# A change to a kernel

A Trainium2 kernel in raw Bass. Each change is traced through the code before it is run; then its result is given, and at the end why.

## The inputs

From the reference program:

~~~python
D_MODEL = 1024
BATCH = 1
SEQ = 256
DEPTH = 2
GRID_W = 64
CTX_LEN = 256
N_MIXERS = 2
N_HEADS = 16
N_KV_HEADS = 4
HEAD_DIM = D_MODEL // N_HEADS
GROUP = N_HEADS // N_KV_HEADS
Q_DIM = N_HEADS * HEAD_DIM
KV_DIM = N_KV_HEADS * HEAD_DIM
WINDOW = 128
BLOCK = 128
ROPE_THETA = 10000.0
ROPE_QUARTER = HEAD_DIM // 4
CONV_WIDTH = 3
D_FF = 2816
N_MOD = 9
RMS_EPS = 1e-6
NEG_INF = -1e30
HALF_STEP = 0.5
GROUP_WIDTH = 256
MIX_WIDTH = 4 * GROUP_WIDTH
Q_BLOCK = 128
EPS = 1e-6
A_HEADS = 4
A_HEAD_DIM = 64
IDX_HEADS = 8
IDX_DIM = 32
TOPK_MAX = 256
REL_BUCKETS = 32
REL_MAX_DIST = 128
B_HEADS = 4
B_KEY_DIM = 32
B_VAL_DIM = 64
B_GATE_RANK = 16
B_GATE_TAU = 16.0
B_CHUNK = 64
C_CHANNELS = 256
C_KERNEL = 31
D_HEADS = 4
D_Q_RANK = 256
D_KV_RANK = 128
D_NOPE = 64
D_ROPE = 32
D_V = 64
D_QK = D_NOPE + D_ROPE
IN_WIDTH = sum(IN_WIDTHS)
_drawn_inputs = setup_inputs
def setup_inputs(seed=0):
    out = dict(first_inputs(seed))
    for name, value in second_inputs(seed + 1).items():
        if name != "x":
            out[name + "_2"] = value
    return out
def setup_inputs(seed=0):
    import zlib
    import numpy as np
    out = dict(_drawn_inputs(seed))
    spreads = {}
    factors = {'attn_sink': 8.0,
     'a_q_norm_2': 8.0,
     'a_k_norm_2': 8.0,
     'b_gate_bias_2': 3.088,
     'b_out_norm_2': 3.081,
     'd_qa_norm_2': 8.0,
     'd_kva_norm_2': 4.753,
     'd_q_norm_2': 8.0,
     'd_k_norm_2': 8.0,
     'rel_bias_2': 2.851}
    for name, (base, spread) in spreads.items():
        noise = np.random.default_rng([zlib.crc32(name.encode()), seed]).standard_normal(out[name].shape)
        drawn = base * np.exp(spread * noise) if base else spread * noise
        out[name] = __import__('jax').numpy.asarray(drawn.astype(out[name].dtype))
    for name, factor in factors.items():
        out[name] = (out[name] * factor).astype(out[name].dtype)
    return out
~~~

## The kernel

This version passes the check below. Parts that the changes do not touch are left out, as marked.

~~~python
from contextlib import ExitStack
import numpy as np
import concourse.bass as bass
from concourse import mybir
F32 = mybir.dt.float32
F32R = mybir.dt.float32r
U32 = mybir.dt.uint32
ACT = mybir.ActivationFunctionType
ALU = mybir.AluOpType
AXX = mybir.AxisListType.X
P = 128
D = 1024
DC = D // P
T = 256
TT = T // P
DFF = 2816
FC = DFF // P
RING = 4
# ... lines 19 to 23 left out
C_A, C_G = 0, 2
B_Q, B_K, B_V, B_G, B_R = 4, 5, 6, 8, 9
D_Q, D_KV, D_PE = 11, 13, 14
A_Q, A_K, A_V, I_Q, I_K, I_W = 15, 17, 19, 21, 23, 24
N_IN = 25
# ... lines 29 to 31 left out
LEVELS = 6
# ... lines 33 to 113 left out
VEC = {}
# ... lines 115 to 124 left out
def build(nc, xin, wst, cvec, vecs, ctabs, attabs, mixtabs, bup, relb, onehot, out):
    es = ExitStack()
    with es:
        def sb(name, shape, dt=F32, ctx=es):
            return ctx.enter_context(nc.sbuf_tensor(name, shape, dt))
        sems = {}
        def S(name):
            if name not in sems:
# ... lines 133 to 138 stand in the diff
        gt = sb("gt", [P, 2, 2 * T])
        ut = sb("ut", [P, 2, 2 * T])
        sq = sb("sq", [P, 2, 2 * T])
        modb = sb("modb", [4, 512])
        rt = sb("rt", [P, 2 * T])
        rstd = sb("rstd", [P, 2 * T])
# ... lines 145 to 148 left out
        MOD = sb("MOD", [P, 2, NMOD * DC, 2])
        CA = sb("CA", [P, 2, 3, DC, 2])
        CG = sb("CG", [P, 2, 3, DC, 2])
        epsc = sb("epsc", [P, 1])
        zc = sb("zc", [P, 1])
        stepper = sb("stepper", [P, 4])
        ones, ident, bones64, ones96, permW, permD = (tabs[:, P * i:P * (i + 1)] for i in range(6))
# ... lines 156 to 159 left out
        esel = tabs[:, 6 * P + 3 * T:]
# ... lines 161 to 190 left out
        with ExitStack() as c1:
            AK = sb("AK", [P, 2, 2 * T], F32, c1)
            AV = sb("AV", [P, 2, 2 * T], F32, c1)
            AQ = sb("AQ", [P, DC, T], F32, c1)
# ... lines 195 to 203 left out
        with ExitStack() as c1:
            Z = sb("Z", [P, N_IN, T], F32, c1)
            mtab = sb("mtab", [P, mixtabs.shape[1]], F32, c1)
            sqm = sb("sqm", [P, 8, T], F32, c1)
            rm = sb("rm", [P, 8 * T], F32, c1)
            cnf = sb("cnf", [P, 3, T], F32, c1)
            cn_hi = sb("cn_hi", [P, 3, T], F32R, c1)
            cn_lo = sb("cn_lo", [P, 3, T], F32R, c1)
            with ExitStack() as c2:
                OB = sb("OB", [P, 2, T], F32, c2)
                G1, G2 = OB[:, 0, :], OB[:, 1, :]
                EB = sb("EB", [P, LEVELS + 2, T], F32, c2)
                QP = sb("QP", [P, LEVELS + 1, T], F32, c2)
                KP = sb("KP", [P, LEVELS + 1, T], F32, c2)
# ... lines 218 to 229 stand in the diff
                PR = lambda k: sqm[:, 4:8, :] if k % 2 else DV
                PTm = sb("PTm", [P, TT, 4, T], F32, c2)
                am = sb("am", [P, 2, 16], F32, c2)
        CD, SD, scanm = (mtab[:, T * i:T * (i + 1)] for i in range(3))
        levm = mtab[:, 3 * T:(3 + LEVELS + 1) * T].rearrange("p (l k) -> p l k", l=LEVELS + 1)
        bandW = atab[:, 0:4 * T].rearrange("p (b k) -> p b k", b=2)
# ... lines 236 to 239 left out
        ps = es.enter_context(nc.psum_tensor("ps", [P, 8, 512], F32))
        def unit(b, i, step=4):
            return b + step * i, b % 4, 16 * (b // 4 + 1) + 4 * step * i
        def split_hi(act, b, i=0, step=4):
            if isinstance(i, int) and b + step * i >= UNITS:
                return
            u, s, landed = unit(b, i, step)
            act.wait_ge(S(f"raw_landed{s}"), landed)
            act.activation(w_hi[:, s, :], raw[:, s, :], ACT.Copy).then_inc(S("hi_ready"), 1)
        def split_lo(dve, b, i=0, step=4):
# ... lines 250 to 253 left out
            dve.tensor_tensor(w_lo[:, s, :], raw[:, s, :], w_hi[:, s, :],
                              ALU.subtract).then_inc(S("lo_ready"), 1)
        def tile(pe, s, k, psum, hi, lo, start, stop):
            wh, wl = w_hi[:, s, P * k:P * (k + 1)], w_lo[:, s, P * k:P * (k + 1)]
            pe.matmul(psum, wh, hi, start=start, stop=False)
            pe.matmul(psum, wh, lo, start=False, stop=False)
            return pe.matmul(psum, wl, hi, start=False, stop=stop)
        def mod_unit(pe, b, i, step, q, m):
# ... lines 262 to 264 left out
            pe.wait_ge(S("lo_ready"), u + 1)
# ... lines 266 to 269 left out
            mm.then_inc(S("unit_done"), 1)
        def mod_evacuate(act, done, l, m, col):
            act.wait_ge(S("unit_done"), done)
            act.wait_ge(S("mod_stored"), 16 * m + 1)
            act.activation(modb[:, :], ps[0:4, 6, :], ACT.Copy).then_inc(S("mod_evac"), 1)
# ... lines 275 to 286 left out
        def mod_finish(dve, l):
# ... lines 288 to 295 left out
            for part in range(3):
                for v in range(2):
# ... lines 298 to 301 left out
                    ins = dve.scalar_tensor_tensor(CG[:, l, part, :, v], MOD[:, l, m + 2 * DC:m + 3 * DC, v],
                                                   1.0 if part == 1 else 0.5, vec[:, g + DC:g + 2 * DC],
                                                   ALU.mult, ALU.mult)
            ins.then_inc(S("coef_ready"), 1)
            dve.wait_ge(S("coef_ready"), l + 1)
        def in_unit(pe, b, i, bank, N, step=4, h=None, hi=h_hi, lo=h_lo):
            u, s, _ = unit(b, i, step)
            pe.wait_ge(S("lo_ready"), u + 1)
# ... lines 310 to 313 left out
            mm.then_inc(S("unit_done"), 1)
        def wait_y(eng, c, t):
            if t < DC - 1:
                eng.wait_ge(S("y_done"), (DC - 1) * (c["out"] - 1) + t + 1)
            else:
                eng.wait_ge(S("unit_done"), c["unit"])
# ... lines 320 to 344 left out
        def _(pe):
# ... lines 346 to 368 left out
            def out_pe(c, kind, follower):
# ... lines 370 to 394 left out
                if kind not in ("gu", "gu_mod"):
                    pe.wait_ge(S("gated"), c["hid"])
# ... lines 397 to 407 left out
            def conv_pe(c):
                N, b = c["N"], c["unit"]
                for n in range(DC):
                    if n >= 2:
                        pe.wait_ge(S("gated"), c["hid"] + n - 1)
# ... lines 413 to 420 left out
            def attn_pe(c):
# ... lines 422 to 427 left out
                for n in range(10):
                    src = AK[:, n, 0:T] if n < 2 else AQ[:, n - 2, :]
# ... lines 430 to 451 left out
                def values(n):
                    cc, hf = n // 4, n // 2 % 2
                    pe.wait_ge(S("w_pt"), n + 1)
                    if hf == 0 and cc >= 2:
                        pe.wait_ge(S("gated"), c["hid"] + cc - 1)
# ... lines 457 to 473 left out
            def mix_pe(c):
                b, l = c["unit"], c["l"]
                def need(name, per, k):
                    pe.wait_ge(S(name), per * l + k)
                for n in range(N_IN):
# ... lines 479 to 481 left out
                    if n == B_G + 2:
                        need("m_evac", N_IN, B_G + 1)
                        pe.matmul(ps[:, 4, 0:T], bupt[:, l, :], Z[0:16, B_G, :], start=True, stop=True).then_inc(S("b_gate"), 1)
# ... lines 485 to 489 left out
                    elif n == D_KV + 3:
# ... lines 491 to 493 left out
                        pe.matmul(ps[:, 6, T:2 * T], ones, sqm[:, 2, :], start=True, stop=True).then_inc(S("m_ss1"), 1)
                    elif n == A_K + 4:
                        need("m_sqa", 1, 1)
                        need("b_g", 1, 1)
                        need("b_vb", 2, 1)
                        for m in range(2):
                            mm = pe.matmul(ps[:, 4 + m, :], bones64,
# ... lines 501 to 515 stand in the diff
                    if n == 0:
                        need("b_vb", 2, 2)
                        need("i_w", 1, 1)
                    if n >= 2:
# ... lines 520 to 525 stand in the diff
                    for h in range(4):
                        r = slice(32 * h, 32 * h + 32)
                        for t in range(TT):
                            kk = KP[r, v, P * t:P * (t + 1)] if v < LEVELS else Z[r, B_K, P * t:P * (t + 1)]
                            qq = QP[r, v, P * t:P * (t + 1)] if v < LEVELS else Z[r, B_Q, P * t:P * (t + 1)]
# ... lines 531 to 539 stand in the diff
                            mm = pe.matmul(ps[:, 6, 0:T], ones, sqm[:, n, :], start=(n == 0), stop=(n == 1))
                        mm.then_inc(S("m_ssc"), 1)
                        need("m_rta", 1, 1)
                        for k in range(3):
                            r = slice(64 * (k % 2), 64 * (k % 2) + 64)
                            mm = pe.matmul(ps[:, (7, 4, 5)[k], 0:2 * P], kdT[r, k // 2, :], VB[r, k // 2, :],
# ... lines 546 to 549 left out
                for h in range(4):
                    for t in range(TT):
                        r = slice(64 * (h % 2), 64 * (h % 2) + 64)
                        pe.matmul(ps[r, 4, T * (h // 2) + P * t:T * (h // 2) + P * (t + 1)],
                                  VB[:, t, 64 * h:64 * h + 64], AT[:, h, P * t:P * (t + 1)], start=True, stop=True)
                for m in range(2):
                    for k in range(1, 4):
# ... lines 557 to 592 stand in the diff
                    for h in range(4):
                        mm = pe.transpose(ps[:, 4 + t, P * h:P * (h + 1)], DV[:, h, P * t:P * (t + 1)], ident)
                mm.then_inc(S("d_vt"), 1)
                for m in range(2):
                    for t in range(TT):
                        mm = pe.transpose(ps[:, 7, P * (2 * t + m):P * (2 * t + m + 1)], Z[:, A_V + m, P * t:P * (t + 1)],
                                          ident)
                mm.then_inc(S("a_vt"), 1)
                def scores(k):
                    qb = k % TT
# ... lines 603 to 609 stand in the diff
                        else:
                            r = slice(64 * (h % 2), 64 * (h % 2) + 64)
                            g, qq, kk = pair_slot(h), Z[r, A_Q + h // 2, :], Z[r, A_K + h // 2, :]
                        mm = pe.matmul(ps[:, 4 * (k % 2) + g // 2, T * (g % 2):T * (g % 2) + kc],
                                       qq[:, P * qb:P * (qb + 1)], kk[:, 0:kc], start=True, stop=True)
                    mm.then_inc(S("s_s"), 1)
# ... lines 616 to 623 left out
                def values(k):
                    qb = k % TT
                    need("s_pt", 4, k + 1)
                    for h in range(4):
                        r = slice(64 * (h % 2), 64 * (h % 2) + 64)
                        for t in range(qb + 1):
                            vv, g = (VT[:, t, h, 64:128], h) if k < TT else (VA[:, t, h // 2, r], pair_slot(h))
                            mm = pe.matmul(ps[r, 6 + k // TT, T * (h // 2) + P * qb:T * (h // 2) + P * (qb + 1)], vv,
# ... lines 632 to 637 stand in the diff
                turn(0)
                scores(2)
                turn(1)
                values(0)
                scores(3)
                turn(2)
# ... lines 644 to 675 left out
        def _(act):
            def root(c, N, scale):
                act.wait_ge(S("ss_done"), DC * (c["norm"] + 1))
                act.activation(rt[:, 0:N], ps[:, 4, 0:N], ACT.Sqrt, bias=epsc[:, 0:1],
                               scale=scale).then_inc(S("rt_ready"), 1)
            def square(c, N, n, src):
                if DC * c["norm"] + n - 1 > 0:
                    act.wait_ge(S("ss_done"), DC * c["norm"] + n - 1)
                act.activation(sq[:, n % 2, 0:N], src, ACT.Square).then_inc(S("sq_ready"), 1)
# ... lines 685 to 691 left out
            def pre_act(c):
# ... lines 693 to 697 left out
                for t in range(DC):
                    act.wait_ge(S("tn_ready"), c["h"] + t + 1)
                    for v, r in halves(N):
                        a, s = coef(c["coef"], t, v)
                        ins = act.activation(hf[:, t, r], tn[:, t, r], ACT.Identity, bias=s, scale=a)
                    ins.then_inc(S("hf_ready"), 1)
            def pre2_act(c):
                for t in range(DC):
# ... lines 706 to 711 left out
                    act.activation(h_hi[:, t, 0:T], xT[:, t, 0:T], ACT.Identity, scale=a).then_inc(S("h_hi_ready"), 1)
                root(c, T, 1.0 / D)
            def gu_act(c):
                N, b = c["N"], c["unit"]
                with act.Fori(0, FC // 2) as i:
                    for j in range(2):
# ... lines 718 to 720 left out
                        else:
                            act.wait_ge(S("unit_done"), b + 2 * j + 1 + 4 * i)
# ... lines 723 to 725 left out
            def gu_mod_act(c):
                N, b = c["N"], c["unit"]
                with act.Fori(0, FC // 2) as i:
                    for j in range(2):
                        split_hi(act, b + 4 * j + 2, i, 8)
                        act.wait_ge(S("unit_done"), b + 4 * j + 1 + 8 * i)
# ... lines 732 to 759 left out
            def conv_act(c):
                b = c["unit"]
                for n in range(DC):
# ... lines 763 to 765 left out
                    act.wait_ge(S("unit_done"), first + (3 if n < MOD_CONV else 2))
                    if n >= 2:
                        act.wait_ge(S("cu_ready"), n - 1)
                    act.activation(gt[:, n % 2, :], ps[:, 3 * (n % 2) + 1, :], ACT.Copy).then_inc(S("cg_ready"), 1)
# ... lines 770 to 772 left out
                    if n >= 2:
                        act.wait_ge(S("gated"), c["hid"] + n - 1)
                    w = VEC["convw"] + DC + n
                    act.activation(cy[:, n % 2, :, :], cu[:, n % 2, :, 1:T + 1], ACT.Copy,
                                   scale=vec[:, w:w + 1]).then_inc(S("cy_ready"), 1)
# ... lines 778 to 783 left out
            def attn_act(c):
                b = c["unit"]
                act.wait_ge(S("unit_done"), b)
                act.dma_start(atab[:, :], attabs).then_inc(S("atab_loaded"), 16)
                for n in range(12):
                    split_hi(act, b + n + 2)
                    act.wait_ge(S("unit_done"), b + n + 1)
                    dst = AK[:, n, :] if n < 2 else AV[:, n - 2, :] if n < 4 else AQ[:, n - 4, :]
                    act.activation(dst, ps[:, n % 4, 0:2 * T if n < 4 else T], ACT.Copy).then_inc(S("w_evac"), 1)
                act.wait_ge(S("w_vt"), 1)
                for n in range(2):
                    act.activation(VV[:, :, P * n:P * (n + 1)],
                                   ps[:, 5 + n, :].rearrange("p (t v) -> p t v", t=4), ACT.Copy).then_inc(S("w_vv"), 1)
                def pt(n):
# ... lines 798 to 801 left out
                    act.activation(PTw[:, hf, :, P * qb:P * (qb + 1)],
                                   ps[:, 2 + n % 2, :].rearrange("p (t q) -> p t q", t=4), ACT.Copy).then_inc(S("w_pt"), 1)
                for n in range(32):
# ... lines 805 to 811 left out
                    act.activation(aw[:, n % 2, 3:4], vec[:, sk:sk + 1], ACT.Exp,
                                   bias=aw[:, n % 2, 1:2]).then_inc(S("w_e"), 1)
# ... lines 814 to 816 left out
            def mix_act(c):
                b, l = c["unit"], c["l"]
                def need(name, per, k):
                    act.wait_ge(S(name), per * l + k)
                act.wait_ge(S("unit_done"), b)
                act.dma_start(mtab[:, :], mixtabs).then_inc(S("mtab_loaded"), 16)
                for n in range(N_IN):
                    split_hi(act, b + n + 2)
                    if n >= 6:
# ... lines 826 to 828 left out
                        for q in range(first, first + PER_CHUNK if n < N_IN - 1 else 2 * KTAPS):
                            need("c_tap", 2 * KTAPS, max(q - 3, 2))
                            act.activation(tap(q), hp[:, q % 2, q // 2:q // 2 + T], ACT.Copy,
                                           scale=vec[:, VEC[f"cw{l}"] + q:VEC[f"cw{l}"] + q + 1]).then_inc(S("c_prod"), 1)
                    if n == C_G + 2:
                        need("m_evac", N_IN, C_G + 2)
                        act.activation(Z[:, C_G:C_G + 2, :], Z[:, C_G:C_G + 2, :], ACT.Sigmoid).then_inc(S("c_sig"), 1)
                    elif n == 11:
                        need("b_vt", 1, 1)
                        act.activation(VB[:, :, :].rearrange("p a t -> p (a t)"), ps[:, 5, :], ACT.Copy).then_inc(S("b_vb"), 1)
                    elif n == 12:
# ... lines 840 to 842 left out
                        act.activation(G2, G2, ACT.Exp, scale=-1.0).then_inc(S("b_a"), 1)
                    elif n == 13:
                        need("b_a", 3, 2)
                        act.activation(G2, G2, ACT.Ln, bias=1.0).then_inc(S("b_a"), 1)
                    elif n == 15:
                        need("m_evac", N_IN, D_KV + 1)
                        act.activation(sqm[:, 0:3, :], Z[:, D_Q:D_Q + 3, :], ACT.Square).then_inc(S("m_sq1"), 1)
                    elif n == 16:
                        need("b_e", 1, 1)
                        act.activation(EB[:, :, :], EB[:, :, :], ACT.Exp, scale=1 / 16).then_inc(S("b_p"), 1)
                    elif n == 18:
                        need("m_ss1", 1, 1)
                        act.activation(rm[:, 0:T], ps[:, 6, 0:T], ACT.Sqrt, bias=epsc[:, 0:1], scale=1 / 256)
                        act.activation(rm[:, T:2 * T], ps[:, 6, T:2 * T], ACT.Sqrt, bias=epsc[:, 0:1],
                                       scale=1 / 128).then_inc(S("m_rt"), 1)
                    elif n == 20:
                        need("m_evac", N_IN, A_K + 2)
                        act.activation(sqm[:, 4:8, :], Z[:, A_Q:A_Q + 4, :], ACT.Square).then_inc(S("m_sqa"), 1)
                    elif n == 23:
# ... lines 862 to 867 stand in the diff
                need("b_kt", 1, 1)
                act.activation(kdT[:, :, :].rearrange("p a t -> p (a t)"), ps[:, 6, 0:2 * P], ACT.Copy).then_inc(S("b_vb"), 1)
                for n in range(16):
                    kc = P * (n // 8 + 1)
                    need("i_s", 16, n + 1)
                    if n >= 2:
                        need("i_a", 16, n - 1)
                    act.activation(RI(n)[:, 0:kc], ps[:, 6 + n % 2, 0:kc], ACT.Relu, scale=32 ** -0.5).then_inc(S("i_r"), 1)
                need("c_tap", 2 * KTAPS, 2 * KTAPS)
                act.activation(sqm[:, 0:2, :], hc[:, :, :], ACT.Square).then_inc(S("m_sqc"), 1)
                need("m_ssc", 1, 1)
                act.activation(rm[:, 6 * T:7 * T], ps[:, 6, 0:T], ACT.Sqrt, bias=epsc[:, 0:1],
# ... lines 880 to 907 stand in the diff
                                   ACT.Copy).then_inc(S("d_vt2"), 1)
                need("a_vt", 1, 1)
                act.activation(VA[:, :, :, :].rearrange("p t a v -> p (t a v)"), ps[:, 7, :], ACT.Copy).then_inc(S("a_vt2"), 1)
                def exponentials(k):
                    kc = P * (k % TT + 1)
                    m = am[:, k % 2, :]
                    need("s_nm", 4, k + 1)
                    for h in range(4):
                        ins = act.activation(PR(k)[:, h, 0:kc], LG(k)[:, h, 0:kc], ACT.Exp, bias=m[:, 4 + h:5 + h],
                                             accum_out=m[:, 8 + h:9 + h])
                    ins.then_inc(S("s_e"), 1)
                def turned(k):
# ... lines 920 to 923 left out
                    for t in range(qb + 1):
                        ins = act.activation(PTm[:, t, :, P * qb:P * (qb + 1)],
                                             ps[:, 2 + t, :].rearrange("p (h q) -> p h q", h=4), ACT.Copy)
                    ins.then_inc(S("s_pt"), 1)
# ... lines 928 to 943 left out
            act.activation(cs[:, :, 0:2], cv[:, :, :], ACT.Copy).then_inc(S("cs_ready"), 1)
            act.wait_ge(S("bias_rows"), 1)
            act.activation(sqb[:, :, :], ps[:, 1:5, 0:384], ACT.Copy).then_inc(S("bias_copied"), 1)
# ... lines 947 to 974 left out
        def _(dve):
            def recip(c, N):
                dve.wait_ge(S("rt_ready"), c["norm"] + 1)
                dve.reciprocal(rstd[:, 0:N], rt[:, 0:N]).then_inc(S("rstd_ready"), 1)
# ... lines 979 to 994 left out
                        dve.scalar_tensor_tensor(xT[:, t, 0:T], ps[:, out_bank(t), 0:T], c["update"], xT[:, t, 0:T],
                                                 ALU.mult, ALU.add).then_inc(S("x_ready"), 1)
# ... lines 997 to 1004 left out
            def gu_late_dve(c):
                b, hid = c["unit"], c["hid"]
                with dve.Fori(0, FC // 2) as i:
                    for j in range(2):
                        split_lo(dve, b + 2 * j + 2, i)
                        dve.wait_ge(S("unit_done"), b + 2 * j + 1 + 4 * i)
                        dve.tensor_tensor(gt[:, j, 0:T], ps[:, j, 0:T], rstd[:, 0:T], ALU.mult).then_inc(S("gate_scaled"), 1)
                        split_lo(dve, b + 2 * j + 3, i)
                        dve.wait_ge(S("unit_done"), b + 2 * j + 2 + 4 * i)
# ... lines 1014 to 1017 left out
                        dve.tensor_tensor(ut[:, j, 0:T], gt[:, j, 0:T], sq[:, j, 0:T], ALU.mult).then_inc(S("gated"), 1)
            def gu_dve(c):
                N, b, hid = c["N"], c["unit"], c["hid"]
# ... lines 1021 to 1029 left out
            def gu_mod_dve(c):
                N, b, hid = c["N"], c["unit"], c["hid"]
# ... lines 1032 to 1050 left out
            def post_dve(c):
                N = c["N"]
                l, part = c["coef"]
                for t in range(DC):
                    dve.wait_ge(S("sq_ready"), DC * c["norm"] + t + 1)
                    for v, r in halves(N):
                        ins = dve.tensor_scalar(gy[:, t, r], ps[:, out_bank(t), r], CG[:, l, part, t, v:v + 1], None, ALU.mult)
# ... lines 1058 to 1073 left out
            def conv_dve(c):
                b, hid = c["unit"], c["hid"]
# ... lines 1076 to 1101 left out
            def attn_dve(c):
                b, hid = c["unit"], c["hid"]
# ... lines 1104 to 1116 left out
                def top(n):
                    qb = n % 2
                    sk = VEC["sink"] + 2 * (n // 4) + n // 2 % 2
                    dve.wait_ge(S("w_s"), n + 1)
                    if n >= 2:
                        dve.wait_ge(S("w_e"), 2 * (n - 1))
                    dve.tensor_tensor(sw[:, n % 2, :], ps[:, SCORE_BANK[n % 4], :], bandW[:, qb, :], ALU.add).then_inc(S("w_sb"), 1)
                    dve.wait_ge(S("w_sb"), n + 1)
                    dve.tensor_reduce(aw[:, n % 2, 0:1], sw[:, n % 2, :], AXX, ALU.max).then_inc(S("w_mx"), 1)
                    dve.wait_ge(S("w_mx"), n + 1)
                    dve.tensor_scalar(aw[:, n % 2, 1:2], aw[:, n % 2, 0:1], vec[:, sk:sk + 1], -1.0, ALU.max,
                                      ALU.mult).then_inc(S("w_nm"), 1)
                def norm(n):
# ... lines 1130 to 1133 left out
                    dve.reciprocal(aw[:, n % 2, 5:6], aw[:, n % 2, 4:5]).then_inc(S("w_rec"), 1)
# ... lines 1135 to 1139 left out
                def head_out(cc):
                    dve.wait_ge(S("w_pv"), 2 * cc + 2)
                    dve.wait_ge(S("ulo_ready"), hid + cc + 1)
                    dve.tensor_copy(ut[:, cc % 2, 0:T], ps[:, 4 + cc % 2, 0:T]).then_inc(S("gated"), 1)
# ... lines 1144 to 1151 left out
            def mix_dve(c):
                b, l, hid = c["unit"], c["l"], c["hid"]
                V = lambda name, i=0: vec[:, VEC[f"{name}{l}"] + i:VEC[f"{name}{l}"] + i + 1]
                def need(name, per, k):
                    dve.wait_ge(S(name), per * l + k)
                step = [S_STEP[0]]
                def then(ins):
                    ins.then_inc(S("dve_step"), 1)
                    step[0] += 1
                    dve.wait_ge(S("dve_step"), step[0])
                bb = EB[:, LEVELS, :]
                for n in range(N_IN):
                    split_lo(dve, b + n + 2)
                    dve.wait_ge(S("unit_done"), b + n + 1)
                    if n == B_Q:
                        dve.scalar_tensor_tensor(Z[:, n, :], ps[:, n % 4, 0:T], 32 ** -0.5, rstd[:, 0:T], ALU.mult,
                                                 ALU.mult).then_inc(S("m_evac"), 1)
                    else:
                        dve.tensor_tensor(Z[:, n, :], ps[:, n % 4, 0:T], rstd[:, 0:T], ALU.mult).then_inc(S("m_evac"), 1)
# ... lines 1171 to 1175 left out
                    elif n == 11:
                        need("b_gate", 1, 1)
                        dve.tensor_scalar(G1, ps[:, 4, 0:T], V("bg"), None, ALU.add).then_inc(S("b_g"), 1)
# ... lines 1179 to 1186 left out
                    elif n == 15:
# ... lines 1188 to 1195 left out
                        dve.tensor_tensor(EB[:, LEVELS + 1, :].rearrange("p (n s) -> p n s", s=64),
                                          w[:, :, 63:64].broadcast_to([P, 4, 64]), w, ALU.subtract).then_inc(S("b_e"), 1)
# ... lines 1198 to 1201 left out
                    elif n == 18:
                        dve.tensor_tensor(KP[:, 0:LEVELS, :], Z[:, B_K:B_K + 1, :].broadcast_to([P, LEVELS, T]),
                                          EB[:, 0:LEVELS, :], ALU.mult)
                        dve.tensor_tensor(KP[:, LEVELS, :], Z[:, B_K, :], EB[:, LEVELS + 1, :], ALU.mult).then_inc(S("b_qk"), 1)
# ... lines 1206 to 1208 left out
                    elif n == 21:
                        for m in range(3):
                            r = rm[:, T:2 * T] if m == 2 else rm[:, 0:T]
                            g = V("dkva") if m == 2 else V("dqa", m)
                            ins = dve.scalar_tensor_tensor(cnf[:, m, :], Z[:, D_Q + m, :], g, r, ALU.mult, ALU.mult)
                        then(ins)
                    elif n == 22:
                        then(dve.tensor_copy(cn_hi[:, :, :], cnf[:, :, :]))
                        dve.tensor_tensor(cn_lo[:, :, :], cnf[:, :, :], cn_hi[:, :, :], ALU.subtract).then_inc(S("d_cn"), 1)
# ... lines 1218 to 1227 left out
                def topk_rounds(qb, rounds):
                    kc = P * (qb + 1)
                    k0 = P if qb == 0 else 0
                    if rounds[0] == 0:
                        then(dve.tensor_tensor(SCI(qb)[:, 0:kc], SCI(qb)[:, 0:kc], caus1[:, k0:k0 + kc], ALU.mult))
                        then(dve.tensor_tensor(WK(0)[:, 0:kc], SCI(qb)[:, 0:kc], caus0[:, k0:k0 + kc], ALU.add))
                    for it in rounds:
                        then(dve.max(m8[:, it % 2, :], WK(it % 2)[:, 0:kc]))
                        then(dve.match_replace(WK(1 - it % 2)[:, 0:kc], m8[:, it % 2, :], WK(it % 2)[:, 0:kc], -3.3e38))
                def topk_bias(qb):
                    kc = P * (qb + 1)
                    k0 = P if qb == 0 else 0
# ... lines 1240 to 1254 stand in the diff
                        then(ins)
                        for k in (1, 2):
                            e = EB[:, LEVELS, 64 * k + 63:64 * k + 64]
                            dve.scalar_tensor_tensor(ST[:, k, :], ST[:, k - 1, :], e, ST[:, k, :], ALU.mult,
                                                     ALU.add).then_inc(S("b_s"), 1)
                            need("b_s", 2, k)
                        need("c_rt", 1, 1)
                        then(dve.reciprocal(rm[:, 6 * T:7 * T], rm[:, 6 * T:7 * T]))
                        for ch in range(2):
# ... lines 1264 to 1281 stand in the diff
                    dve.tensor_copy(ut[:, ch, 0:T], hc[:, ch, :]).then_inc(S("gated"), 1)
# ... lines 1283 to 1314 stand in the diff
                    then(dve.tensor_tensor(dt1[0:96, :, :], ps[0:96, 2 * n:2 * n + 2, :].rearrange("p a (b t) -> p (a b) t", b=2),
                                           SD[0:96, :].unsqueeze(1).broadcast_to([96, 4, T]), ALU.mult))
                    then(dve.tensor_tensor(x[0:96, :, :], x[0:96, :, :], CD[0:96, :].unsqueeze(1).broadcast_to([96, 4, T]),
                                           ALU.mult))
                    dve.tensor_tensor(x[0:96, :, :], x[0:96, :, :], dt1[0:96, :, :], ALU.add).then_inc(S("d_r"), 1)
                    need("d_r", 2, n + 1)
                def top(k):
                    qb = k % TT
                    kc, k0 = P * (qb + 1), P * (1 - qb)
                    lg, m = LG(k)[:, :, 0:kc], am[:, k % 2, :]
                    need("s_s", 4, k + 1)
                    b0 = 4 * (k % 2)
                    src = ps[:, b0:b0 + 2, :].rearrange("p a (b t) -> p (a b) t", b=2)[:, :, 0:kc]
                    if k < TT:
                        then(dve.scalar_tensor_tensor(lg, src, 96 ** -0.5, caus0[:, k0:k0 + kc].unsqueeze(1).broadcast_to([P, 4, kc]),
                                                      ALU.mult, ALU.add))
                    else:
                        then(dve.scalar_tensor_tensor(lg, src, 0.125, biasA[:, :, k0:k0 + kc], ALU.mult, ALU.add))
                        then(dve.tensor_tensor(lg, lg, BI(qb)[:, 0:kc].unsqueeze(1).broadcast_to([P, 4, kc]), ALU.add))
                    then(dve.tensor_reduce(m[:, 0:4], lg, AXX, ALU.max))
                    dve.tensor_scalar(m[:, 4:8], m[:, 0:4], -1.0, None, ALU.mult).then_inc(S("s_nm"), 1)
                def normalise(k):
                    kc, m = P * (k % TT + 1), am[:, k % 2, :]
                    need("s_e", 4, k + 1)
                    then(dve.reciprocal(m[:, 12:16], m[:, 8:12]))
                    for h in range(4):
                        ins = dve.tensor_scalar(PR(k)[:, h, 0:kc], PR(k)[:, h, 0:kc], m[:, 12 + h:13 + h], None, ALU.mult)
                    ins.then_inc(S("s_p"), 1)
                def values_out(a):
                    need("s_pv", 4, 2 * a + 2)
                    for ch in range(2):
                        dve.wait_ge(S("ulo_ready"), hid + 4 + 2 * a + ch + 1)
# ... lines 1347 to 1355 stand in the diff
                S_STEP[0] = step[0]
            dve.memset(epsc[:, :], EPS)
            dve.memset(zc[:, :], 0.0).then_inc(S("init"), 1)
            dve.wait_ge(S("small_loaded"), 96)
            dve.tensor_copy(rbb[:, :, :], rl[:, :].unsqueeze(2).broadcast_to([32, 4, P])).then_inc(S("rbb_ready"), 1)
            dve.wait_ge(S("cs_ready"), 1)
# ... lines 1362 to 1391 left out
        def _(pool):
# ... lines 1393 to 1421 left out
            def split_hidden(c, k, par, N, hi, lo):
                pool.wait_ge(S("gated"), c["hid"] + k + 1)
                pool.tensor_copy(hi[:, k, 0:N], ut[:, par, 0:N]).then_inc(S("uhi_ready"), 1)
                pool.wait_ge(S("uhi_ready"), c["hid"] + k + 1)
# ... lines 1426 to 1600 left out
~~~

## The check

Each version is built for the chip and then run in the instruction-level simulator with its race detector on. The run must end, and the outputs must be finite and agree with the reference within bounds. A version can fail by a data race, a semaphore race, a deadlock, NaN or inf, wrong values, a read of memory that it has not written, or a refusal by the build. The simulator fills memory that was never written with NaN and refuses most reads of bytes that still belong to an earlier tile.

## Change 1, to the kernel above

~~~diff
--- before.py
+++ after.py
@@ -133,6 +133,9 @@
                 sems[name] = es.enter_context(nc.semaphore(name))
             return sems[name]
         xT = sb("xT", [P, DC, 2 * T])
+        with ExitStack() as c1:
+            z_hi = sb("z_hi", [P, DC, 2 * T], F32, c1)
+            z_lo = sb("z_lo", [P, DC, 2 * T], F32, c1)
         h_hi = sb("h_hi", [P, DC, 2 * T], F32R)
         h_lo = sb("h_lo", [P, DC, 2 * T], F32R)
         w_hi = sb("w_hi", [P, RING, D], F32R)
@@ -218,12 +221,10 @@
                 AT = sb("AT", [P, 4, T], F32, c2)
                 kdT = sb("kdT", [P, TT, P], F32, c2)
                 VB = sb("VB", [P, TT, 2 * P], F32, c2)
-                ST = sqm[:, 5:8, :]
+                ST = Z[:, C_A:C_A + 3, :]
             with ExitStack() as c2:
-                DQ = sb("DQ", [P, 4, T], F32, c2)
-                DK = sb("DK", [P, 4, T], F32, c2)
-                DV = sb("DV", [P, 4, T], F32, c2)
-                dt1 = sb("dt1", [P, 4, T], F32, c2)
+                DQ, DK, DV, dt1 = z_hi[:, 0:4, T:], z_hi[:, 4:8, T:], z_lo[:, 0:4, T:], z_lo[:, 4:8, T:]
+                sb("past_OB", [P, 2, T], F32, c2)
                 VA = sb("VA", [P, TT, 2, P], F32, c2)
                 VT = sb("VT", [P, TT, 4, P], F32, c2)
                 LG = lambda k: sqm[:, 0:4, :] if k % 2 else dt1
@@ -501,15 +502,20 @@
                                            sqm[:, 4 + 2 * m:6 + 2 * m, :].rearrange("p a t -> p (a t)"),
                                            start=True, stop=True)
                         mm.then_inc(S("m_ssa"), 1)
-                need("m_evac", N_IN, N_IN)
-                for t in range(TT):
-                    mm = pe.transpose(ps[:, 7, 8 * t:8 * t + 8], Z[0:8, I_W, P * t:P * (t + 1)], ident[0:8, 0:8])
-                mm.then_inc(S("i_wt"), 1)
-                need("b_qk", 1, 1)
+                need("d_cn", 1, 1)
+                pe.wait_ge(S("lo_ready"), b + N_IN + 1)
+                need("m_rta", 1, 1)
                 need("m_rt", 1, 1)
-                for t in range(TT):
-                    mm = pe.transpose(ps[:, 6, P * t:P * (t + 1)], KP[:, LEVELS, P * t:P * (t + 1)], ident)
-                mm.then_inc(S("b_kt"), 1)
+                for h in range(4):
+                    for k in range(2):
+                        mm = tile(pe, (b + N_IN) % RING, 4 * k + h, ps[:, 4 + h // 2, T * (h % 2):T * (h % 2 + 1)], cn_hi[:, k, :],
+                                  cn_lo[:, k, :], k == 0, k == 1)
+                mm.then_inc(S("unit_done"), 1)
+                pe.wait_ge(S("lo_ready"), b + N_IN + 2)
+                for h in range(4):
+                    mm = tile(pe, (b + N_IN + 1) % RING, h, ps[:, 6 + h // 2, T * (h % 2):T * (h % 2 + 1)], cn_hi[:, 2, :],
+                              cn_lo[:, 2, :], True, True)
+                mm.then_inc(S("unit_done"), 1)
                 def index_head(n):
                     qb, h = n // 8, n % 8
                     r = slice(32 * (h % 4), 32 * (h % 4) + 32)
@@ -520,6 +526,8 @@
                         need("i_r", 16, n - 1)
                     pe.matmul(ps[:, 6 + n % 2, 0:P * (qb + 1)], Z[r, I_Q + h // 4, P * qb:P * (qb + 1)],
                               Z[r, I_K, 0:P * (qb + 1)], start=True, stop=True).then_inc(S("i_s"), 1)
+                need("m_evac", N_IN, N_IN)
+                need("b_qk", 1, 1)
                 for v in range(LEVELS + 1):
                     if v >= 1:
                         need("b_at", LEVELS + 1, v)
@@ -531,9 +539,25 @@
                             mm = pe.matmul(ps[:, h, P * t:P * (t + 1)], kk, qq, start=True, stop=True)
                             if (h, t) == (3, TT - 1):
                                 mm.then_inc(S("b_lv"), 1)
-                            if v < TT:
-                                index_head(8 * v + TT * h + t)
-                    if v == TT:
+                            if 1 <= v <= TT:
+                                index_head(8 * (v - 1) + TT * h + t)
+                    if v == 0:
+                        need("d_e", 4, 3)
+                        for t in range(TT):
+                            mm = pe.transpose(ps[:, 7, 8 * t:8 * t + 8], Z[0:8, I_W, P * t:P * (t + 1)], ident[0:8, 0:8])
+                        mm.then_inc(S("i_wt"), 1)
+                        for t in range(TT):
+                            mm = pe.transpose(ps[:, 6, P * t:P * (t + 1)], KP[:, LEVELS, P * t:P * (t + 1)], ident)
+                        mm.then_inc(S("b_kt"), 1)
+                    elif v == LEVELS - 1:
+                        need("d_sq", 1, 1)
+                        need("c_rt", 1, 1)
+                        for h in range(4):
+                            mm = pe.matmul(ps[:, 6, :].rearrange("p (a t) -> p a t", a=2), esel[0:96, 96 - 32 * h:224 - 32 * h],
+                                           sqm[0:96, :, :].rearrange("p (a h) t -> p h a t", a=2)[:, h], start=(h == 0),
+                                           stop=(h == 3))
+                        mm.then_inc(S("d_ss"), 1)
+                    elif v == TT + 1:
                         need("i_r", 16, 16)
                         need("m_sqc", 1, 1)
                         for n in range(2):
@@ -557,36 +581,19 @@
                         mm = pe.matmul(ps[:, 5, T * m + 64 * k:T * m + 64 * (k + 1)], ST[:, k - 1, P * m:P * (m + 1)],
                                        QP[:, LEVELS, 64 * k:64 * (k + 1)], start=True, stop=True)
                 mm.then_inc(S("b_o"), 1)
-                need("b_sq", 1, 1)
-                pe.matmul(ps[:, 6, :], bones64, sqm[:, 0:2, :].rearrange("p a t -> p (a t)"), start=True,
-                          stop=True).then_inc(S("b_ss"), 1)
-                need("d_cn", 1, 1)
-                pe.wait_ge(S("lo_ready"), b + N_IN + 1)
-                for h in range(4):
-                    for k in range(2):
-                        mm = tile(pe, (b + N_IN) % RING, 4 * k + h, ps[:, h // 2, T * (h % 2):T * (h % 2 + 1)], cn_hi[:, k, :],
-                                  cn_lo[:, k, :], k == 0, k == 1)
-                mm.then_inc(S("unit_done"), 1)
-                pe.wait_ge(S("lo_ready"), b + N_IN + 2)
-                for h in range(4):
-                    mm = tile(pe, (b + N_IN + 1) % RING, h, ps[:, 2 + h // 2, T * (h % 2):T * (h % 2 + 1)], cn_hi[:, 2, :],
-                              cn_lo[:, 2, :], True, True)
-                mm.then_inc(S("unit_done"), 1)
-                need("d_sq", 1, 1)
-                for h in range(4):
-                    mm = pe.matmul(ps[:, 0, :].rearrange("p (a t) -> p a t", a=2), esel[0:96, 96 - 32 * h:224 - 32 * h],
-                                   sqm[0:96, :, :].rearrange("p (a h) t -> p h a t", a=2)[:, h], start=(h == 0),
-                                   stop=(h == 3))
-                mm.then_inc(S("d_ss"), 1)
                 need("d_rr", 1, 1)
                 for h in range(4):
                     mm = pe.matmul(ps[0:96, h, :], ones[32 * h:32 * h + 1, 0:96], rm[32 * h:32 * h + 1, 0:2 * T],
                                    start=True, stop=True)
                 mm.then_inc(S("d_rb"), 1)
+                need("b_sq", 1, 1)
+                need("d_rt", 1, 1)
+                pe.matmul(ps[:, 6, :], bones64, sqm[:, 0:2, :].rearrange("p a t -> p (a t)"), start=True,
+                          stop=True).then_inc(S("b_ss"), 1)
                 need("d_n", 2, 2)
                 for n in range(4):
-                    src = (DQ if n < 2 else DK)[0:96, 2 * (n % 2):2 * (n % 2) + 2, :].rearrange("p a t -> p (a t)")
-                    mm = pe.matmul(ps[0:96, n, :], permD[0:96, 0:96], src, start=True, stop=True)
+                    src = (DQ if n < 2 else DK)[0:96, 2 * (n % 2):2 * (n % 2) + 2, :]
+                    mm = pe.matmul(ps[0:96, n, :].rearrange("p (a t) -> p a t", a=2), permD[0:96, 0:96], src, start=True, stop=True)
                 mm.then_inc(S("d_perm"), 1)
                 need("d_e", 4, 4)
                 for t in range(TT):
@@ -603,7 +610,7 @@
                     kc = P * (qb + 1)
                     if k >= 2:
                         need("s_nm", 4, k - 1)
-                        need("a_n", 1, 1)
+                        need("a_n", 2, 2)
                     for h in range(4):
                         if k < TT:
                             g, qq, kk = h, DQ[0:96, h, :], DK[0:96, h, :]
@@ -632,6 +639,7 @@
                                            PTm[:, t, g, P * qb:P * (qb + 1)], start=(t == 0), stop=(t == qb))
                     mm.then_inc(S("s_pv"), 1)
                 need("d_r", 2, 2)
+                need("b_rt", 1, 1)
                 scores(0)
                 need("d_vt2", 2, 2)
                 scores(1)
@@ -862,6 +870,15 @@
                         need("m_ssa", 1, 1)
                         act.activation(rm[:, 2 * T:6 * T], ps[:, 4:6, :].rearrange("p a t -> p (a t)"), ACT.Sqrt,
                                        bias=epsc[:, 0:1], scale=1 / 64).then_inc(S("m_rta"), 1)
+                act.wait_ge(S("unit_done"), b + N_IN + 2)
+                act.activation(DQ[:, :, :], ps[:, 4:6, :].rearrange("p a (b t) -> p (a b) t", b=2), ACT.Copy).then_inc(S("d_e"), 1)
+                act.activation(DV[:, :, :], ps[:, 6:8, :].rearrange("p a (b t) -> p (a b) t", b=2), ACT.Copy).then_inc(S("d_e"), 1)
+                act.activation(DK[0:64, :, :], ps[0:64, 6:8, :].rearrange("p a (b t) -> p (a b) t", b=2),
+                               ACT.Copy).then_inc(S("d_e"), 1)
+                act.activation(DK[64:96, :, :], Z[64:96, D_PE, :].unsqueeze(1).broadcast_to([32, 4, T]),
+                               ACT.Copy).then_inc(S("d_e"), 1)
+                split_hi(act, b + N_IN + 2)
+                split_hi(act, b + N_IN + 3)
                 need("i_wt", 1, 1)
                 act.activation(iw[:, :, :].rearrange("p a t -> p (a t)"), ps[:, 7, 0:16], ACT.Copy,
                                scale=8 ** -0.5).then_inc(S("i_w"), 1)
@@ -880,28 +897,18 @@
                                scale=1 / 256).then_inc(S("c_rt"), 1)
                 need("c_n", 1, 1)
                 act.activation(hc[:, :, :], hc[:, :, :], ACT.Silu).then_inc(S("c_silu"), 1)
+                need("d_e", 4, 4)
+                act.activation(sqm[0:96, 0:4, :], DQ[0:96, :, :], ACT.Square)
+                act.activation(sqm[0:96, 4:8, :], DK[0:96, :, :], ACT.Square).then_inc(S("d_sq"), 1)
+                need("d_ss", 1, 1)
+                act.activation(rm[:, 0:2 * T], ps[:, 6, :], ACT.Sqrt, bias=epsc[:, 0:1], scale=1 / 96).then_inc(S("d_rt"), 1)
                 need("b_o", 1, 1)
                 act.activation(OB[:, :, :].rearrange("p a t -> p (a t)"), ps[:, 4, :], ACT.Copy).then_inc(S("b_oc"), 1)
                 need("b_oi", 1, 1)
                 act.activation(sqm[:, 0:2, :], OB[:, :, :], ACT.Square).then_inc(S("b_sq"), 1)
                 need("b_ss", 1, 1)
-                act.activation(rm[:, 0:2 * T], ps[:, 6, :], ACT.Sqrt, bias=epsc[:, 0:1], scale=1 / 64).then_inc(S("b_rt"), 1)
+                act.activation(rm[:, 6 * T:8 * T], ps[:, 6, :], ACT.Sqrt, bias=epsc[:, 0:1], scale=1 / 64).then_inc(S("b_rt"), 1)
                 act.activation(Z[:, B_R:B_R + 2, :], Z[:, B_R:B_R + 2, :], ACT.Silu).then_inc(S("b_silu"), 1)
-                act.wait_ge(S("gated"), c["hid"] + 4)
-                act.wait_ge(S("unit_done"), b + N_IN + 2)
-                act.activation(DQ[:, :, :], ps[:, 0:2, :].rearrange("p a (b t) -> p (a b) t", b=2), ACT.Copy).then_inc(S("d_e"), 1)
-                act.activation(DV[:, :, :], ps[:, 2:4, :].rearrange("p a (b t) -> p (a b) t", b=2), ACT.Copy).then_inc(S("d_e"), 1)
-                act.activation(DK[0:64, :, :], ps[0:64, 2:4, :].rearrange("p a (b t) -> p (a b) t", b=2),
-                               ACT.Copy).then_inc(S("d_e"), 1)
-                act.activation(DK[64:96, :, :], Z[64:96, D_PE, :].unsqueeze(1).broadcast_to([32, 4, T]),
-                               ACT.Copy).then_inc(S("d_e"), 1)
-                split_hi(act, b + N_IN + 2)
-                split_hi(act, b + N_IN + 3)
-                need("d_e", 4, 4)
-                act.activation(sqm[0:96, 0:4, :], DQ[0:96, :, :], ACT.Square)
-                act.activation(sqm[0:96, 4:8, :], DK[0:96, :, :], ACT.Square).then_inc(S("d_sq"), 1)
-                need("d_ss", 1, 1)
-                act.activation(rm[:, 0:2 * T], ps[:, 0, :], ACT.Sqrt, bias=epsc[:, 0:1], scale=1 / 96).then_inc(S("d_rt"), 1)
                 need("d_vt", 1, 1)
                 for t in range(TT):
                     act.activation(VT[:, t, :, :], ps[:, 4 + t, :].rearrange("p (h v) -> p h v", h=4),
@@ -1240,15 +1247,24 @@
                     then(dve.tensor_scalar(SEL[:, 0:kc], WK(0)[:, 0:kc], -3.3e38, None, ALU.is_equal))
                     then(dve.tensor_tensor(SEL[:, 0:kc], SEL[:, 0:kc], caus1[:, k0:k0 + kc], ALU.mult))
                     then(dve.tensor_scalar(BI(qb)[:, 0:kc], SEL[:, 0:kc], 1.0, -NEG, ALU.subtract, ALU.mult))
-                need("i_w", 1, 1)
+                def sparse_norm(n):
+                    r = slice((2 + 2 * n) * T, (4 + 2 * n) * T)
+                    then(dve.reciprocal(rm[:, r], rm[:, r]))
+                    z = Z[:, A_Q + 2 * n:A_Q + 2 * n + 2, :]
+                    dve.scalar_tensor_tensor(z, z, V("ak") if n else V("aq"), rm[:, r].rearrange("p (a t) -> p a t", a=2),
+                                             ALU.mult, ALU.mult).then_inc(S("a_n"), 1)
                 for v in range(LEVELS + 1):
-                    if v < TT:
-                        for n in range(8 * v, 8 * v + 8):
+                    if v == 0:
+                        need("m_rta", 1, 1)
+                        sparse_norm(0)
+                    elif v <= TT:
+                        need("i_w", 1, 1)
+                        for n in range(8 * (v - 1), 8 * v):
                             index_add(n)
-                    elif v == 2:
+                    elif v == 3:
                         need("c_tap", 2 * KTAPS, 2 * KTAPS)
                         topk_rounds(0, range(0, 4))
-                    elif v == 3:
+                    elif v == 4:
                         need("b_st", 1, 1)
                         for k in range(3):
                             ins = dve.tensor_tensor(ST[:, k, :], ps[:, (7, 4, 5)[k], 0:2 * P], bmask, ALU.mult)
@@ -1264,18 +1280,17 @@
                             ins = dve.scalar_tensor_tensor(hc[:, ch, :], hc[:, ch, :], V("cn", ch), rm[:, 6 * T:7 * T],
                                                            ALU.mult, ALU.mult)
                         ins.then_inc(S("c_n"), 1)
-                    elif v == 4:
+                    elif v == 5:
                         topk_rounds(0, range(4, 8))
                         topk_bias(0)
-                    elif v == 5:
+                    elif v == 6:
                         topk_rounds(1, range(0, 4))
-                    elif v == 6:
-                        topk_rounds(1, range(4, 8))
-                        topk_bias(1)
                     need("b_lv", LEVELS + 1, v + 1)
                     need("b_at", LEVELS + 1, v) if v else need("b_zero", 1, 1)
                     mask = levm[:, v:v + 1, :].bitcast(U32).broadcast_to([P, 4, T])
                     dve.copy_predicated(AT[:, :, :], mask, ps[:, 0:4, 0:T]).then_inc(S("b_at"), 1)
+                need("d_rt", 1, 1)
+                dve.reciprocal(rm[:, 0:2 * T], rm[:, 0:2 * T]).then_inc(S("d_rr"), 1)
                 need("c_silu", 1, 1)
                 for ch in range(2):
                     dve.wait_ge(S("ulo_ready"), hid + ch + 1)
@@ -1283,32 +1298,22 @@
                 need("b_oc", 1, 1)
                 dve.tensor_tensor(OB[:, :, 64:T], OB[:, :, 64:T], ps[:, 5, :].rearrange("p (a t) -> p a t", a=2)[:, :, 64:T],
                                   ALU.add).then_inc(S("b_oi"), 1)
+                need("d_rb", 1, 1)
+                for n, x in enumerate((DQ, DK)):
+                    dve.scalar_tensor_tensor(x[0:96, :, :], x[0:96, :, :], (V("dk") if n else V("dq"))[0:96, :],
+                                             ps[0:96, 0:4, T * n:T * (n + 1)], ALU.mult, ALU.mult).then_inc(S("d_n"), 1)
                 need("b_rt", 1, 1)
                 need("b_oi", 1, 1)
-                then(dve.reciprocal(rm[:, 0:2 * T], rm[:, 0:2 * T]))
+                then(dve.reciprocal(rm[:, 6 * T:8 * T], rm[:, 6 * T:8 * T]))
                 then(dve.scalar_tensor_tensor(OB[:, :, :], OB[:, :, :], V("bo"),
-                                              rm[:, 0:2 * T].rearrange("p (a t) -> p a t", a=2), ALU.mult, ALU.mult))
+                                              rm[:, 6 * T:8 * T].rearrange("p (a t) -> p a t", a=2), ALU.mult, ALU.mult))
                 need("b_silu", 1, 1)
                 for ch in range(2):
                     dve.wait_ge(S("ulo_ready"), hid + 2 + ch + 1)
                     dve.tensor_tensor(ut[:, ch, 0:T], OB[:, ch, :], Z[:, B_R + ch, :], ALU.mult).then_inc(S("gated"), 1)
                 dve.wait_ge(S("gated"), hid + 4)
-                need("m_rta", 1, 1)
-                then(dve.reciprocal(rm[:, 2 * T:6 * T], rm[:, 2 * T:6 * T]))
-                for n in range(2):
-                    ins = dve.scalar_tensor_tensor(Z[:, A_Q + 2 * n:A_Q + 2 * n + 2, :], Z[:, A_Q + 2 * n:A_Q + 2 * n + 2, :],
-                                                   V("ak") if n else V("aq"),
-                                                   rm[:, (2 + 2 * n) * T:(4 + 2 * n) * T].rearrange("p (a t) -> p a t", a=2),
-                                                   ALU.mult, ALU.mult)
-                ins.then_inc(S("a_n"), 1)
                 split_lo(dve, b + N_IN + 2)
                 split_lo(dve, b + N_IN + 3)
-                need("d_rt", 1, 1)
-                dve.reciprocal(rm[:, 0:2 * T], rm[:, 0:2 * T]).then_inc(S("d_rr"), 1)
-                need("d_rb", 1, 1)
-                for n, x in enumerate((DQ, DK)):
-                    dve.scalar_tensor_tensor(x[0:96, :, :], x[0:96, :, :], (V("dk") if n else V("dq"))[0:96, :],
-                                             ps[0:96, 0:4, T * n:T * (n + 1)], ALU.mult, ALU.mult).then_inc(S("d_n"), 1)
                 need("d_n", 2, 2)
                 need("d_perm", 1, 1)
                 for n, x in enumerate((DQ, DK)):
@@ -1347,9 +1352,15 @@
                         dve.tensor_copy(ut[:, ch, 0:T], ps[:, 6 + a, T * ch:T * (ch + 1)]).then_inc(S("gated"), 1)
                 dve.wait_ge(S("bias_loaded"), 16)
                 top(0)
-                for k in range(1, 4):
-                    top(k)
-                    normalise(k - 1)
+                sparse_norm(1)
+                top(1)
+                normalise(0)
+                topk_rounds(1, range(4, 8))
+                topk_bias(1)
+                top(2)
+                normalise(1)
+                top(3)
+                normalise(2)
                 normalise(3)
                 values_out(0)
                 values_out(1)
~~~

### Trace

1. The diff, hunk by hunk.
- Allocation: `z_hi`, `z_lo` ([P, 8, 512] F32) are taken and released before `h_hi`, `h_lo`.
- c2: `ST` moves to Z[0:3]. `DQ`, `DK`, `DV`, `dt1` become columns T: of z_hi/z_lo. `past_OB` is added.
- PE after the input loop: the two D units run first, into banks 4..7. The i_wt and b_kt transposes drop to v=0, and d_ss moves to v=5.
- PE index heads run at v=1,2; the b_st group runs at v=3.
- PE tail: d_rb comes before b_ss, d_perm takes a strided operand, and scores waits on `a_n` with per 2 and on b_rt.
- ACT: the d_e copies come directly after the loop, d_sq/d_rt before b_oc, and b_rt writes rm[6T:8T].
- DVE: `sparse_norm` is split in two, the v steps shift by one, d_rr/d_n come earlier, and topk_rounds(1, 4..8) sits after normalise(0).

2. Do z_hi and h_hi share bytes safely? Each is 8*512*4 = 16 KiB. The inner stack closes before `h_hi` is made, so h_hi takes z_hi's place and h_lo takes z_lo's. Peak space does not grow. Mix input units evacuate `ps[:, n % 4, 0:T]`, and pre2_act writes `h_hi[:, t, 0:T]`, so the mix's live h columns are 0:T. DQ begins at column T of each row. The first write into it follows `act.wait_ge(S("unit_done"), b + N_IN + 2)`, after every input unit. No overlap shows.

3. Are the strided views legal? DQ is [P, 4, 256] with row step 512. A flattening `p a t -> p (a t)` would not hold on it; the permD line drops that and uses `[0:96, 2, T]` against `ps[0:96, n, :].rearrange("p (a t) -> p a t", a=2)`, 512 columns in one bank. The printed uses of DV, dt1 and DK index three dimensions. The views are good.

4. The second c2 against the first, in KiB. First: OB 0-2, EB 2-10, QP 10-17, KP 17-24, AT 24-28, kdT 28-29, VB 29-31. Second: past_OB 0-2, VA 2-4, VT 4-8, PTm 8-16, am from 16. So VA and VT lie on EB, PTm on EB[6:8] and QP[0:6], and am on QP[6]. EB is last read in print at v=4 (`e = EB[:, LEVELS, ...]`). VT is written after d_vt, and PE issues that after `need("d_n", 2, 2)`, which DVE raises after the v loop. QP[6] is read by the b_o matmuls; top(0) writes am after d_r, which follows b_oi and hence b_oc and b_o. OB, still read for `gated`, is covered only by past_OB, which nobody writes.

5. Banks 4..7 for the early D units. Bank 4/5 tenants were m_ssa, read by ACT before m_rta. Bank 6 held m_ss1, read before m_rt. Both are awaited. `lo_ready b + N_IN + 1` and `+ 2` are met by split_lo at n=23 and n=24, and split_hi runs equally far in its loop. d_cn comes at DVE n=22. None of these waits on a D unit, so there is no cycle.

6. ACT copies 4:6 to DQ and 6:8 to DV and DK, making d_e 3, then DK[64:96], making 4. PE at v=0 issues banks 0..3, signals b_lv, then `need("d_e", 4, 3)` before writing 7 and 6. Count 3 covers both readers of banks 6,7. i_w and b_vb then guard index_head(0) at v=1, which overwrites bank 6.

7. Index loop by hand. At v=1 PE gives n = 8*0 + 2h + t = 0..7; at v=2, 8..15. DVE adds range(0,8) at v=1 and range(8,16) at v=2, before waiting b_lv. PE's n=2 needs i_r 1; ACT's n=2 needs i_a 1 from DVE, already in index_add. At v=1 PE first needs b_at 1, which DVE raises at v=0 from b_lv 1. The loop advances, and the last trip ends at n=15.

8. v=3: PE waits i_r 16 and m_sqc, then writes m_ssc to bank 6 and the three state products to 7, 4, 5. The D copies left 4,5 under d_e 3. DVE reads those banks at v=4 under b_st. v=5: PE waits d_sq and c_rt; c_rt is the read of bank 6. d_sq waits c_n, raised by DVE at v=4, before the b_at 5 that PE needs at v=5. PE signals b_lv 6 before waiting d_sq, so DVE is not held. No deadlock.

9. sqm: d_sq fills slots 0:8. Slots 0:2 were read by m_ssc, and ACT waited on that. The old ST at 5:8 would have been overwritten while PE still needed it; the move to Z[0:3] removes this. b_sq refills 0:2 after ACT waited d_ss, so the d_ss read is over.

10. Is Z[0:3] dead at v=4? It holds C_A and C_G[0]. The convolution products printed read `hp`, and DVE waited c_tap at its full count at v=3. Where `tap`, `WK`, `SCI` and `SEL` live is left out. If WK lay on Z[0:3], ST at v=4 would break rounds 4..8 of block 0. The printed lines show no such overlay; the question stays open.

11. rm: m_rt columns 0:2T were consumed by cnf before d_cn, so d_rt may overwrite them. Columns 6T:7T were read by the hc scaling before c_n, which ACT awaits; b_rt then writes 6T:8T, the end of an 8T buffer. sparse_norm uses 2T:4T and 4T:6T, untouched by both.

12. Tail order. DVE: d_rr, gated, b_oi, then need d_rb, d_n, then need b_rt. PE: d_rr wait, d_rb, then b_sq and d_rt waits, b_ss, d_n wait. ACT: d_rt, b_oc, need b_oi, b_sq, b_ss, b_rt. d_rb needs only d_rr; b_sq needs b_oi, which precedes DVE's d_rb wait. It closes without a ring. Bank 6 for b_ss waits d_rt, its previous reader. Banks 0..3 for d_perm wait d_n 2, the d_rb readers.

13. Banks 4,5 for d_vt: bank 4 is read by b_oc, and b_oi needs b_oc; bank 5 is read by b_oi, earlier on DVE than d_n, and PE holds b_sq too. The Trainium skill's PSUM page warns that two engines in one bank and quadrant at once collide; these waits keep them apart.

14. `a_n` now rises twice per layer and is awaited as 2*l + 2. Its second rise is after top(0). scores(2) needs s_nm 1 and a_n 2; top(1) only needs scores(1), issued earlier on PE. So PE waits and then proceeds.

15. Delayed top-k: topk_bias(1) precedes top(3), where BI(1) is read; BI(0) is ready at v=5 for top(2). top(2) reuses dt1 and am[0] after normalise(0), which waited s_e. WK must survive from v=6 through top(1), which writes sqm[0:4], and exponentials, which write DV and sqm[4:8]. WK's home is again left out.

16. Weight slots: split_hi(b + N_IN + 2) reuses the slot of b + N_IN - 2, done under the ACT wait; split_lo follows hi_ready. Semaphore totals per layer stay: d_e 4, d_n 2, d_r 2, unit_done +2.

17. Weighing: no printed line gives a certain fault. The riskiest new access is DQ in columns T: of h_hi, closed by the unit_done wait and the 0:T use. What remains is a possible overlay of the unseen WK/SEL/SCI with Z[0:3] or sqm, which would show as wrong values or a race. The forecast is a pass.

Verdict before the run: it passes the check (chance of passing: 70 in 100).

### Result

The version passed the check.

## Why change 1 passed

A near version failed with a data race:

~~~text
PsumBankConflict: PSUM bank conflict (core 0): PE WRITE(ps) and the earlier DVE READ(ps) both use PSUM bank 0, partitions 0-31, and nothing orders them: the earlier instruction is DVE instruction #1328 and engine PE is only synchronized with DVE instructions through #1327.
Prior Instruction I-12494 : DVE TensorTensor wait:S[unit_done]>=551 out=[dt.float32@Z_set+6144:[[6400, 128], [1, 256]]] in=[dt.float32@ps_set:[[4096, 128], [1, 256]], dt.float32@rstd_set:[[512, 128], [1, 256]]] op=AluOpType.mult  update:S[m_evac]++1
[cut]
~~~

From that version to this one:

~~~diff
--- before.py
+++ after.py
@@ -527,4 +527,6 @@
                     pe.matmul(ps[:, 6 + n % 2, 0:P * (qb + 1)], Z[r, I_Q + h // 4, P * qb:P * (qb + 1)],
                               Z[r, I_K, 0:P * (qb + 1)], start=True, stop=True).then_inc(S("i_s"), 1)
+                need("m_evac", N_IN, N_IN)
+                need("b_qk", 1, 1)
                 for v in range(LEVELS + 1):
                     if v >= 1:
@@ -541,10 +543,8 @@
                                 index_head(8 * (v - 1) + TT * h + t)
                     if v == 0:
-                        need("m_evac", N_IN, N_IN)
-                        need("d_e", 4, 2)
+                        need("d_e", 4, 3)
                         for t in range(TT):
                             mm = pe.transpose(ps[:, 7, 8 * t:8 * t + 8], Z[0:8, I_W, P * t:P * (t + 1)], ident[0:8, 0:8])
                         mm.then_inc(S("i_wt"), 1)
-                        need("b_qk", 1, 1)
                         for t in range(TT):
                             mm = pe.transpose(ps[:, 6, P * t:P * (t + 1)], KP[:, LEVELS, P * t:P * (t + 1)], ident)
~~~

The easiest break is the score matmul at `v == 0`, which writes bank `h`, 0 first. Input unit n = 24 also uses `n % 4` = bank 0, and DVE empties it there into `Z`. The moved `need("m_evac", N_IN, N_IN)`, placed before the `v` loop, keeps PE out until that read ends.

The early D units' waits stop one instruction short. `lo_ready` at `b + N_IN + 2` is raised by `split_lo` at n = 24, which DVE issues just before the evacuation. The near version had no other wait before its `v == 0` matmuls, and its message fits exactly: PE synchronized through #1327, the read is #1328, the output at `Z_set+6144` = 24 * 256, on bank 0. PE's line is not named; the bank-0 score matmul is the likely writer.

The rule is the PSUM page's: two engines must not touch one bank and quadrant together. The message applies it.

The same lines raise `d_e` from 2 to 3. Count 2 covers the `DQ` and `DV` copies, but ACT's `DK[0:64]` copy still reads `ps[0:64, 6:8, :]` when the transposes write banks 7 and 6. That second hazard was not reported in any run shown.

On a chip. No chip run of this version is shown, and a pass in the simulator leaves that open.

The trace in hindsight. The forecast was right. Step 6 came nearest: "Count 3 covers both readers of banks 6,7" is true (`DV` raises 2, `DK[0:64]` raises 3), and it is one of the lines that differ from the near version. The same step sends PE to "banks 0..3" without asking who last read them, and no step quotes the moved `m_evac` wait, so the closest risk stayed unchecked. Steps 10 and 15 left the home of `WK`, `SCI` and `SEL` open; the pass settles, for the checker only, that no overlay breaks the run. Step 16's "split_lo follows hi_ready" rested on left-out lines.

To carry over. When PE work is moved ahead of a wait, list the last reader of every bank the next matmuls write, and check that the awaited increment comes from that read, from a later compute instruction or drain of the same engine, or from an engine that had itself waited for one of these, and not from the instruction just before it.
